# A change to a kernel

A Trainium2 kernel in Tile. Each change is traced through the code before it is run; then its result is given, and at the end why.

## The inputs

From the reference program:

~~~python
D_MODEL = 1024
BATCH = 1
SEQ = 512
DEPTH = 1
SSD_EXPAND = 2
SSD_D_INNER = SSD_EXPAND * D_MODEL
SSD_HEAD_DIM = 64
SSD_N_HEADS = SSD_D_INNER // SSD_HEAD_DIM
SSD_N_GROUPS = 4
SSD_HEADS_PER_GROUP = SSD_N_HEADS // SSD_N_GROUPS
SSD_D_STATE = 128
SSD_CONV_WIDTH = 4
SSD_CHUNK = 128
SSD_CONV_DIM = SSD_D_INNER + 2 * SSD_N_GROUPS * SSD_D_STATE
DT_MIN = 1e-3
DT_MAX = 1e-1
SC_WIDTH = D_MODEL
SC_CONV_WIDTH = 3
N_BRANCHES = 2
D_FF = 2816
FFN_CONV_WIDTH = 3
EPS = 1e-6
IN_SPLIT_SIZES = (SSD_D_INNER, SSD_CONV_DIM, SSD_N_HEADS,
                  SC_WIDTH, SC_WIDTH, SC_WIDTH, N_BRANCHES * D_MODEL)
D_IN_PROJ = sum(IN_SPLIT_SIZES)
HEAD_DIM = 64
MIX_WIDTH = D_MODEL
FOURIER_WIDTH = MIX_WIDTH // 2
ATTN_WIDTH = MIX_WIDTH - FOURIER_WIDTH
N_FOURIER_GROUPS = FOURIER_WIDTH // HEAD_DIM
N_SLOTS = ATTN_WIDTH // HEAD_DIM
DILATED_CONFIGS = ((128, 1), (512, 4), (2048, 16))
N_CFG = len(DILATED_CONFIGS)
N_ATTN_HEADS = N_SLOTS * N_CFG
NORM_EPS = 1e-6
def setup_inputs(seed=0):
    out = dict(first_inputs(seed))
    for name, value in second_inputs(seed + 1).items():
        if name != "x":
            out[name + "_2"] = value
    return out
def setup_inputs(seed=0):
    import zlib
    import numpy as np
    out = dict(_drawn_inputs(seed))
    spreads = {}
    factors = {'mix_post_g': 3.247,
     'ssd_conv_b': 8.0,
     'ssd_d': 4.335,
     'ssd_norm_g': 5.893,
     'ffn_pre_g': 2.853,
     'ffn_post_g': 3.795,
     'ffn_conv_b': 6.899,
     'norm_w_2': 6.819,
     'q_norm_w_2': 8.0,
     'k_norm_w_2': 8.0}
    for name, (base, spread) in spreads.items():
        noise = np.random.default_rng([zlib.crc32(name.encode()), seed]).standard_normal(out[name].shape)
        drawn = base * np.exp(spread * noise) if base else spread * noise
        out[name] = __import__('jax').numpy.asarray(drawn.astype(out[name].dtype))
    for name, factor in factors.items():
        out[name] = (out[name] * factor).astype(out[name].dtype)
    return out
~~~

## The kernel

This version passes the check below. Parts that the changes do not touch are left out, as marked.

~~~python
from contextlib import ExitStack
import concourse.bass as bass
import concourse.tile as tile
from concourse import mybir
from concourse._compat import with_exitstack
F32 = mybir.dt.float32
F32R = mybir.dt.float32r
I32 = mybir.dt.int32
AF = mybir.ActivationFunctionType
ALU = mybir.AluOpType
AX = mybir.AxisListType
S = 512
D = 1024
EPS = 1e-6
DI = 2048
NH = 32
DFF = 2816
KFF = DFF // 128
O_XBC = 2048
O_DT = 5120
O_SC = 5152
O_GT = 8224
@with_exitstack
def hybrid_fourier_attention_kernel(ctx: ExitStack, tc: tile.TileContext, A: dict, out: bass.AP):
# ... lines 25 to 28 left out
    cst = ctx.enter_context(tc.tile_pool(name="cst", bufs=1))
    wp = ctx.enter_context(tc.tile_pool(name="wp", bufs=2))
    hp = ctx.enter_context(tc.tile_pool(name="hp", bufs=1))
    pp = ctx.enter_context(tc.tile_pool(name="pp", bufs=2, space=bass.MemoryType.PSUM))
    sp = ctx.enter_context(tc.tile_pool(name="sp", bufs=4))
    def psum(tag):
        return pp.tile([128, 512], F32, tag=tag, bufs=4 if tag == "mm" else 2, name=tag)
    def mm(ps, l, r, start, stop):
        nc.tensor.matmul(ps, l, r, start=start, stop=stop)
    def mm3(ps, a, b, start=True, stop=True):
        mm(ps, a[0], b[0], start, False)
        mm(ps, a[0], b[1], False, False)
        mm(ps, a[1], b[0], False, stop)
    def act(o, i, f=AF.Copy, **kw):
        return nc.scalar.activation(out=o, in_=i, func=f, **kw)
    def tt(o, a, b, op):
        return nc.vector.tensor_tensor(out=o, in0=a, in1=b, op=op)
    def ts(o, a, s1, op0, s2=None, op1=None):
        if op1 is None:
            nc.vector.tensor_scalar(out=o, in0=a, scalar1=s1, scalar2=None, op0=op0)
        else:
            nc.vector.tensor_scalar(out=o, in0=a, scalar1=s1, scalar2=s2, op0=op0, op1=op1)
    def stt(o, a, s, b, op0, op1):
        nc.vector.scalar_tensor_tensor(out=o, in0=a, scalar=s, in1=b, op0=op0, op1=op1)
    MUL, ADD, SUB = ALU.mult, ALU.add, ALU.subtract
    ALL = slice(None)
    def split(src, h, l, scale=None):
        if scale is None:
            return act(h, src), tt(l, src, h.bitcast(F32), SUB)
        else:
            act(h, src, scale=scale)
            stt(l, src, scale, h.bitcast(F32), MUL, SUB)
    def cut(p, *ix):
        return tuple(t[ix] for t in p)
    def pair(pool, shape, tag, bufs=1):
        return (pool.tile(shape, F32R, tag=tag + "h", name=tag + "h", bufs=bufs),
                pool.tile(shape, F32R, tag=tag + "l", name=tag + "l", bufs=bufs))
    def rsqrt(v, w):
        t = lambda nm, dt=F32: sp.tile([128, w], dt, tag=f"rs_{nm}{w}", name=nm, bufs=4 if w == 1 else 1)
        y0 = t("y0", I32)
        ts(y0, v.bitcast(I32), -0.5, MUL, float(0x5F3759DF), ADD)
        y = y0.bitcast(F32)
        for last in (False, True):
            a, z, p = t("a"), t("z"), t("p")
            if w == 1:
                stt(z, y, v, y, MUL, MUL)
            else:
                tt(a, y, y, MUL)
                tt(z, a, v, MUL)
            yn = t("y1" if last else "ym")
            if last:
                ts(p, z, -0.5, MUL, 1.5, ADD)
                tt(yn, p, y, MUL)
            else:
                r = t("r")
                ts(p, z, 0.375, MUL, -1.25, ADD)
                tt(r, p, z, MUL)
                stt(yn, r, 1.875, y, ADD, MUL)
            y = yn
        return y
    def rrms(ss, n, w):
        v = sp.tile([128, w], F32, tag=f"rs_v{w}", name="v", bufs=4 if w == 1 else 1)
        ts(v, ss, 1.0 / n, MUL, EPS, ADD)
        return rsqrt(v, w)
    def rrms2(sa, sb):
        t = lambda nm: sp.tile([128, 1], F32, tag=f"rr_{nm}", name=nm)
        v, q, y, z, p, r = (t(n) for n in "vqyzpr")
        if sa is None:
            e = eps
        else:
            e = t("e")
            ts(e, sa, D * EPS, ADD)
        act(q, sb, AF.Sqrt, bias=e)
        tt(v, sb, e, ADD)
        nc.vector.reciprocal(out=y, in_=q)
        stt(z, y, v, y, MUL, MUL)
        ts(p, z, -0.5 * D ** 0.5, MUL, 1.5 * D ** 0.5, ADD)
        tt(r, p, y, MUL)
        return r
    def wraw(w, c0, nc_, k0, nk):
        raw = wp.tile([128, nk, nc_], F32, tag="wr", name="wr")
        nc.sync.dma_start(
            out=raw, in_=w[k0 * 128:(k0 + nk) * 128, c0:c0 + nc_].rearrange("(k p) c -> p k c", p=128))
        return raw
    def wsub(raw):
        sh = [128, raw.shape[1], raw.shape[2]]
        h = wp.tile(sh, F32R, tag="wh", name="wh", bufs=4)
        l = wp.tile(sh, F32R, tag="wl", name="wl", bufs=4)
        split(raw, h, l)
        return (h, l)
    def proj_n(ps, wc, hT, sl=ALL, k0=0):
        nk = wc[0].shape[1]
        for k in range(nk):
            mm3(ps, cut(wc, ALL, k), cut(hT, ALL, k0 + k, sl), k == 0, k == nk - 1)
    def units_n(w, c0, n, hT, fin, k0=0, nk=8, l0=0, tag="mm"):
        box = {}
        per = min(2048 // (nk * 128), n)
        def unit(i):
            if i % per == 0:
                box["raw"] = wraw(w, c0 + i * 128, min(per, n - i) * 128, k0, nk)
            o = (i % per) * 128
            wc = wsub(box["raw"][:, :, o:o + 128])
            ps = psum(tag)
            proj_n(ps, wc, hT, k0=l0)
            fin(i, ps)
        return [lambda i=i: unit(i) for i in range(n)]
    def units_s(w, c0, lhs, fin, first=None, late=None):
        box = {}
        wd = 256 if first else 512
        per = 1024 // wd
        def unit(o, st):
            if st == 0 and o == 0 and first:
                box["w"] = first
            elif st == 0:
                raws = [wraw(w, c0 + o, wd, k0, 2 * per) for k0 in range(0, 8, 2 * per)]
                with after(late):
                    box["w"] = [wsub(r[:, i:i + per]) for r in raws for i in (0, per)]
            ps = psum("mm")
            for k in range(8):
                mm3(ps[:, 0:wd], cut(lhs, ALL, k, slice(st * 128, st * 128 + 128)), cut(box["w"][k // per], ALL, k % per),
                    k == 0, k == 7)
            fin(slice(o, o + wd), st, ps[:, 0:wd])
        return [lambda o=o, st=st: unit(o, st) for o in range(0, 512, wd) for st in range(4)]
    def after(ins):
        stack = ExitStack()
        for i in ins or []:
            stack.enter_context(tc.issue_after(i))
        return stack
    def weave(main, side):
        done = 0
        for i, m in enumerate(main):
            m()
            upto = (i + 1) * len(side) // len(main)
            while done < upto:
                side[done]()
                done += 1
        for f in side[done:]:
            f()
    ident = cst.tile([128, 128], F32, name="ident")
    ones = cst.tile([128, 128], F32, name="ones")
    nc.vector.memset(ones, 1.0)
    eps = cst.tile([128, 1], F32, name="eps")
    nc.vector.memset(eps, D * EPS)
    NCA, NCB, NCC, NCD = 120, 120, 88, 88
    cols = cst.tile([128, NCA + NCB + NCC + NCD], F32, name="cols")
    def v128(ap):
        return ap.rearrange("(t p) -> t p", p=128)
    def load_cols(parts, c0, n):
        st = sp.tile([128, 128], F32, tag="colst", name="colst", bufs=2)
        r = 0
        for ap, cnt in parts:
            nc.sync.dma_start(out=st[r:r + cnt, :], in_=ap)
            r += cnt
        def put():
            ps = psum("tr")
            nc.tensor.transpose(ps[:, 0:n], st[0:n, :], ident[0:n, 0:n])
            nc.vector.tensor_copy(cols[:, c0:c0 + n], ps[:, 0:n])
        return put
    C_MG, C_AB, C_SCW, C_SG, C_QW, C_KW = 0, 8, 56, 80, 96, 108
    C_CW = NCA
    C_CB = C_CW + 96
    C_FW = NCA + NCB
    C_FW2 = NCA + NCB + NCC
    C_FB = C_FW2 + 44
    def col(i, n=1):
        return cols[:, i:i + n]
    hT = (hp.tile([128, 8, S], F32R, tag="hh", name="hh"), hp.tile([128, 8, S], F32R, tag="hl", name="hl"))
    c_col = cst.tile([128, 8], F32, name="c_col")
    sds = ExitStack()
    sd = sds.enter_context(tc.tile_pool(name="sd", bufs=1))
    start = ExitStack()
    s0 = start.enter_context(tc.tile_pool(name="s0", bufs=1))
    crow = s0.tile([8, 128], F32, name="crow")
    xt = [s0.tile([128, D], F32, tag=f"x{st}", name=f"x{st}") for st in range(4)]
    sc_segs = [O_SC + D, O_SC + 2 * D, O_SC]
    raw_a, raw_w = {}, {}
    def load_x(st):
        nc.sync.dma_start(out=xt[st], in_=x_d[st * 128:(st + 1) * 128, :])
    def load_ada(k):
        t = raw_a[k] = s0.tile([128, 8, 256], F32, tag="adar", name="adar", bufs=3)
        for i, c0 in ((0, D), (1, 0)):
            nc.sync.dma_start(
                out=t[:, :, i * 128:(i + 1) * 128],
                in_=ada_w[:, c0 + k * 128:c0 + (k + 1) * 128].rearrange("(k p) c -> p k c", p=128))
    def load_w0(k):
        t = raw_w[k] = s0.tile([128, 768], F32, tag="w0r", name="w0r", bufs=3)
        for i, c0 in enumerate(sc_segs):
            nc.sync.dma_start(out=t[:, i * 256:(i + 1) * 256], in_=w_in[k * 128:(k + 1) * 128, c0:c0 + 256])
    def norm_x(st):
        sq = s0.tile([128, D], F32, tag="sq", name="sq")
        ss = sp.tile([128, 1], F32, tag="ss", name="ss")
        act(sq, xt[st], AF.Square, accum_out=ss)
        return rrms2(None, ss)
    def ada_sum(k):
        accs = [s0.tile([128, 256], F32, tag=f"ada{i}", name=f"acc{i}", bufs=2) for i in range(2)]
        for j in range(8):
            a = accs[j % 2]
            if j < 2:
                ts(a, raw_a[k][:, j, :], c_col[:, j:j + 1], MUL)
            else:
                stt(a, raw_a[k][:, j, :], c_col[:, j:j + 1], a, MUL, ADD)
        tt(accs[0], accs[0], accs[1], ADD)
        return accs[0]
    ab1 = sp.tile([128, 8], F32, tag="ab1", name="ab1", bufs=1)
    pss = [psum("mm") for _ in range(4)] + [psum("aux") for _ in range(2)]
    mod = sp.tile([128, 16], F32, tag="mod", name="mod", bufs=1)
    w0, pts = [], {}
    def split_w0(k):
        wc = pair(s0, [128, 768], "w0", 3)
        act(wc[0], raw_w[k])
        nc.gpsimd.tensor_tensor(out=wc[1], in0=raw_w[k], in1=wc[0].bitcast(F32), op=SUB)
        w0.append(wc)
    def turn_x(k, sts=range(4)):
        if k not in pts:
            pts[k] = psum("tr")
        for st in sts:
            nc.tensor.transpose(pts[k][:, st * 128:(st + 1) * 128], xt[st][:, k * 128:(k + 1) * 128], ident)
    def mod_k(k, acc):
        ps = psum("tr")
        for i in range(2):
            mm(ps[:, i:i + 1], acc[:, i * 128:(i + 1) * 128], ones[:, 0:1], True, True)
        ts(mod[:, 2 * k:2 * k + 1], ps[:, 0:1], ab1[:, k:k + 1], ADD, col(C_MG + k), MUL)
        tt(mod[:, 2 * k + 1:2 * k + 2], ps[:, 1:2], col(C_AB + k), ADD)
    def h_k(k):
        sb = dict(scale=mod[:, 2 * k:2 * k + 1], bias=mod[:, 2 * k + 1:2 * k + 2])
        pt = pts.pop(k)
        act(hT[0][:, k, :], pt, AF.Identity, **sb)
        hf = s0.tile([128, S], F32, tag="hf", name="hf", bufs=2)
        act(hf, pt, AF.Identity, **sb)
        return lambda: tt(hT[1][:, k, :], hf, hT[0][:, k, :].bitcast(F32), SUB)
    with tc.manual_schedule(engines={mybir.EngineType.DVE, mybir.EngineType.Activation}):
        nc.sync.dma_start(out=crow, in_=A["c"].rearrange("o (t p) -> (o t) p", p=128))
        nc.sync.dma_start(out=ident, in_=A["ident"])
        for st in range(2):
            load_x(st)
        load_ada(0)
        load_x(2)
        put = load_cols(
            [(v128(A["mix_pre_g"][0]), 8), (v128(A["ada_b"][0]), 48),
             (A["sc_conv_w"][0].rearrange("k (t p) -> (k t) p", p=128), 24),
             (v128(A["ssd_norm_g"][0]), 16), (A["q_norm_w_2"].rearrange("(t h) d -> t (h d)", h=2), 12),
             (A["k_norm_w_2"].rearrange("(t h) d -> t (h d)", h=2), 12)], 0, NCA)
        load_x(3)
        load_w0(0)
        load_ada(1)
        load_w0(1)
        cps = psum("tr")
        nc.tensor.transpose(cps[:, 0:8], crow, ident[0:8, 0:8])
        act(c_col, cps[:, 0:8], AF.Silu)
        r = [norm_x(st) for st in range(2)]
        for st in range(2):
            act(xt[st], xt[st], scale=r[st])
        turn_x(0, (0, 1))
        acc = ada_sum(0)
        r = norm_x(2)
        ts(xt[2], xt[2], r, MUL)
        put()
        ts(ab1, col(C_AB + 8, 8), 1.0, ADD)
        mod_k(0, acc)
        r = norm_x(3)
        ts(xt[3][:, 0:256], xt[3][:, 0:256], r, MUL)
        turn_x(0, (2, 3))
        split_w0(0)
        low = h_k(0)
        act(xt[3][:, 256:], xt[3][:, 256:], scale=r)
        acc = ada_sum(1)
        low()
        split_w0(1)
        turn_x(1)
        mod_k(1, acc)
        h_k(1)()
    def next_k(k):
        load_ada(k)
        load_w0(k)
        split_w0(k)
        turn_x(k)
        mod_k(k, ada_sum(k))
        h_k(k)()
    def proj_k(k):
        for i, ps in enumerate(pss):
            mm3(ps, cut(w0[k], ALL, slice(i * 128, i * 128 + 128)), cut(hT, ALL, k), k == 0, k == 7)
    for k in range(8):
        if k < 6:
            next_k(k + 2)
        proj_k(k)
    start.close()
    scs = ExitStack()
    scp = scs.enter_context(tc.tile_pool(name="scp", bufs=2, side="right", reuse_waits="tile"))
    scT = pair(scp, [128, 8, S], "scT")
    load_cols([(A["ssd_conv_w"][0].rearrange("k (t p) -> (k t) p", p=128), 96), (v128(A["ssd_conv_b"][0]), 24)],
              NCA, NCB)()
    load_cols([(A["ffn_conv_w"][0, 0:2].rearrange("k (t p) -> (k t) p", p=128), 88)], NCA + NCB, NCC)()
    load_cols([(v128(A["ffn_conv_w"][0, 2]), 44), (v128(A["ffn_conv_b"][0]), 44)], NCA + NCB + NCC, NCD)()
    ymix_d = tc.dram_tile([D, S], F32, name="ymix_d")
    gate_d = tc.dram_tile([D, S], F32, name="gate_d")
    mod_d = tc.dram_tile([4, D], F32, name="mod_d")
    arow_d = tc.dram_tile([1, 128 * 128], F32, name="arow_d")
    def sc_tile(j, cs, ph, pb):
        t = scp.tile([128, S], F32, tag="sct", name="sct")
        tt(t, ph, cs, MUL)
        a = scp.tile([128, S], F32, tag="sca", name="sca")
        act(a, t, scale=col(C_SCW + 16 + j))
        stt(a[:, 1:], t[:, :S - 1], col(C_SCW + 8 + j), a[:, 1:], MUL, ADD)
        stt(a[:, 2:], t[:, :S - 2], col(C_SCW + j), a[:, 2:], MUL, ADD)
        tt(a, pb, a, MUL)
        split(a, scT[0][:, j, :], scT[1][:, j, :])
    def sc_evac(pc):
        cs = scp.tile([128, S], F32, tag="cs", name="cs", bufs=3)
        act(cs, pc)
        return cs
    for j in range(2):
        sc_tile(j, sc_evac(pss[j]), pss[2 + j], pss[4 + j])
    main = []
    box = {}
    for jp in range(1, 4):
        def fc(i, ps):
            box["c", i] = sc_evac(ps)
        def fh(i, ps):
            box["h", i] = ps
        def fb(i, ps, jp=jp):
            sc_tile(jp * 2 + i, box["c", i], box["h", i], ps)
        main += units_n(w_in, O_SC + D + jp * 256, 2, hT, fc)
        main += units_n(w_in, O_SC + 2 * D + jp * 256, 2, hT, fh)
        main += units_n(w_in, O_SC + jp * 256, 2, hT, fb)
    for jp in range(4):
        def fg(i, ps):
            t2 = scp.tile([128, S], F32, tag="cs", name="t2", bufs=3)
            act(t2, ps, AF.Tanh, scale=0.5)
            box["g", i] = t2
        def fy(i, ps, jp=jp):
            ym = scp.tile([128, S], F32, tag="sct", name="ym")
            stt(ym, box["g", i], 1.0, ps, ADD, MUL)
            r0 = (jp * 2 + i) * 128
            nc.sync.dma_start(out=ymix_d[r0:r0 + 128, :], in_=ym)
        main += units_n(w_in, O_GT + D + jp * 256, 2, hT, fg)
        main += units_n(A["w_sc_out"][0], jp * 256, 2, scT, fy)
    adas = ExitStack()
    adp = adas.enter_context(tc.tile_pool(name="adp", bufs=1, reuse_waits="tile"))
    one_r = adp.tile([128, 1], F32R, name="one_r")
    act(one_r, ones[:, 0:1])
    def ada_row(r, part, half, gain, one):
        c0 = part * D + half * 512
        sl = slice(half * 512, half * 512 + 512)
        acc = adp.tile([128, 512], F32, tag="ada", name="acc1", bufs=2)
        for k0 in (0, 4):
            raw = adp.tile([128, 4, 512], F32, tag="adr", name="adr", bufs=2)
            nc.sync.dma_start(
                out=raw, in_=ada_w[k0 * 128:(k0 + 4) * 128, c0:c0 + 512].rearrange("(k p) c -> p k c", p=128))
            for k in range(4):
                if k0 + k == 0:
                    ts(acc, raw[:, 0, :], c_col[:, 0:1], MUL)
                else:
                    stt(acc, raw[:, k, :], c_col[:, k0 + k:k0 + k + 1], acc, MUL, ADD)
        row = adp.tile([1, 2, 512], F32, tag="row", name="row")
        nc.sync.dma_start(out=row[:, 0, :], in_=A["ada_b"][:, c0:c0 + 512])
        if gain is not None:
            nc.sync.dma_start(out=row[:, 1, :], in_=gain[:, sl])
        ps = psum("aux")
        parts = pair(adp, [128, 512], "ads")
        split(acc, *parts)
        for i in range(2):
            mm(ps[0:1, :], one_r, parts[i], i == 0, i == 1)
        tt(row[:, 0, :], ps[0:1, :], row[:, 0, :], ADD)
        if gain is not None:
            stt(row[:, 0, :], row[:, 0, :], 1.0 if one else 0.0, row[:, 1, :], ADD, MUL)
        nc.sync.dma_start(out=mod_d[r:r + 1, sl], in_=row[:, 0, :])
    side = []
    for r, (part, gain, one) in enumerate(
            ((2, A["mix_post_g"], False), (3, None, False), (4, A["ffn_pre_g"], True), (5, A["ffn_post_g"], False))):
        for half in range(2):
            side.append(lambda r=r, part=part, half=half, gain=gain, one=one: ada_row(r, part, half, gain, one))
    triu = sd.tile([128, 128], F32, name="triu")
    dbc = sd.tile([128, NH], F32, name="dbc")
    N1 = lambda nm: sd.tile([128, 128], F32, name=nm)
    dt, acs, dcs, eac, cdk = (N1(n) for n in ("dt", "acs", "dcs", "eac", "cdk"))
    def dt_all(i, pdt):
        dtp = adp
        nc.sync.dma_start(out=triu, in_=A["triu"])
        nc.sync.dma_start(out=dbc, in_=A["ssd_d"].broadcast_to([128, NH]))
        dtb = dtp.tile([32, 1], F32, name="dtb")
        nc.sync.dma_start(out=dtb, in_=A["ssd_dt_bias"].rearrange("o h -> h o"))
        alog = dtp.tile([128, NH], F32, name="alog")
        nc.sync.dma_start(out=alog, in_=A["ssd_a_log"].broadcast_to([128, NH]))
        dtT = dtp.tile([32, S], F32, name="dtT")
        ts(dtT, pdt[0:32, :], dtb, ADD)
        pt = psum("tr")
        for c in range(4):
            nc.tensor.transpose(pt[:, c * 32:(c + 1) * 32], dtT[:, c * 128:(c + 1) * 128], ident[0:32, 0:32])
        ptv = pt[:, 0:128]
        N2 = lambda nm: dtp.tile([128, 128], F32, name=nm)
        rl, nx, e, den, tq, t2, pl, adt, arow, alast = (
            N2(n) for n in ("rl", "nx", "sp_e", "den", "tq", "tq2", "pl", "adt", "arow", "alast"))
        ts(rl, ptv, 0.0, ALU.max)
        ts(nx, ptv, 0.0, ALU.min)
        stt(nx, nx, 2.0, ptv, MUL, SUB)
        act(e, nx, AF.Exp)
        ts(den, e, 2.0, ADD)
        nc.vector.reciprocal(out=den, in_=den)
        tt(tq, e, den, MUL)
        tt(t2, tq, tq, MUL)
        ts(pl, t2, 1.0 / 17, MUL, 1.0 / 15, ADD)
        for n in (13, 11, 9, 7, 5, 3, 1):
            tt(pl, pl, t2, MUL)
            ts(pl, pl, 1.0 / n, ADD)
        tt(pl, pl, tq, MUL)
        stt(dt, pl, 2.0, rl, MUL, ADD)
        ea = dtp.tile([128, NH], F32, name="ea")
        act(ea, alog, AF.Exp)
        v3 = lambda t: t.rearrange("p (c h) -> p c h", c=4)
        tt(v3(adt), v3(dt), ea.unsqueeze(1).to_broadcast([128, 4, NH]), MUL)
        ts(adt, adt, -1.0, MUL)
        pa = psum("tr")
        mm(pa[:, 0:128], triu, adt, True, True)
        mm(pa[:, 128:256], ones, adt, True, True)
        mm(pa[:, 256:384], adt, triu, True, True)
        nc.vector.tensor_copy(acs, pa[:, 0:128])
        nc.vector.tensor_copy(alast, pa[:, 128:256])
        nc.vector.tensor_copy(arow, pa[:, 256:384])
        nc.sync.dma_start(out=arow_d.rearrange("o (r l) -> (o r) l", l=128), in_=arow)
        tt(dcs, alast, acs, SUB)
        act(dcs, dcs, AF.Exp)
        act(eac, acs, AF.Exp)
        act(cdk, alast, AF.Exp)
    main += units_n(w_in, O_DT, 1, hT, dt_all)
    weave(main[:6], [])
    weave(main[6:-3], side)
    for f in main[-3:]:
        f()
    scs.close()
    adas.close()
    acc_s = ExitStack()
    accp = acc_s.enter_context(tc.tile_pool(name="accp", bufs=1, side="right", reuse_waits="tile"))
    yacc = accp.tile([128, 8, S], F32, name="yacc")
    ssd = ExitStack()
    s1 = ssd.enter_context(tc.tile_pool(name="s1", bufs=1, reuse_waits="tile"))
    def hb(t, c, g):
        return t[:, c * 32 + g * 8:c * 32 + g * 8 + 8].unsqueeze(2).to_broadcast([128, 8, 64])
    def h8(t):
        return t.rearrange("p (h d) -> p h d", h=8)
    def conv_silu(ps, t, a):
        act(a, ps, AF.Identity, scale=col(C_CW + 72 + t), bias=col(C_CB + t))
        for j in (1, 2, 3):
            stt(a[:, j:], ps[:, :S - j], col(C_CW + (3 - j) * 24 + t), a[:, j:], MUL, ADD)
        act(a, a, AF.Silu)
        return a
    def transposes(src):
        ps = psum("tr")
        for c in range(4):
            nc.tensor.transpose(ps[:, c * 128:(c + 1) * 128], src[:, c * 128:(c + 1) * 128], ident)
        return ps
    G = [dict() for _ in range(4)]
    def xs_units(g):
        def fin(i, ps):
            if i == 0:
                G[g]["xs"] = s1.tile([128, 4, 512], F32, tag="xs", name="xs", bufs=2)
            a = conv_silu(ps, g * 4 + i, s1.tile([128, S], F32, tag="cv", name="cv", bufs=3))
            act(G[g]["xs"][:, :, i * 128:(i + 1) * 128], transposes(a).rearrange("p (c n) -> p c n", c=4))
        return units_n(w_in, O_XBC + g * 512, 4, hT, fin)
    def bc_units(g):
        def fb(i, ps):
            bT = conv_silu(ps, 16 + g, s1.tile([128, S], F32, tag="bT", name="bT", bufs=2))
            G[g]["B"] = bT
            G[g]["Bn"] = pair(s1, [128, S], "Bn")
            split(transposes(bT), *G[g]["Bn"])
        def fc(i, ps):
            G[g]["C"] = conv_silu(ps, 20 + g, s1.tile([128, S], F32, tag="cT", name="cT", bufs=1))
            G[g]["Cp"] = pair(s1, [128, S], "Cp")
            split(G[g]["C"], *G[g]["Cp"])
        return units_n(w_in, O_XBC + DI + g * 128, 1, hT, fb) + units_n(w_in, O_XBC + DI + 512 + g * 128, 1, hT, fc)
    def z_units(g):
        def fin(sl, st, ps):
            z = s1.tile([128, 512], F32, tag="z", name="z", bufs=5)
            act(z, ps, AF.Silu)
            G[g].setdefault("z", []).append(z)
        return units_s(w_in, g * 512, hT, fin)
    def ssd_steps(g):
        q = G[g]
        st_ = {}
        def scores():
            ps = psum("aux")
            for c in range(4):
                sl = slice(c * 128, (c + 1) * 128)
                mm(ps[:, sl], q["B"][:, sl], q["C"][:, sl], True, True)
            q["scm"] = s1.tile([128, 4, 128], F32, tag="scm", name="scm")
            tt(q["scm"], ps.rearrange("p (c l) -> p c l", c=4), triu.unsqueeze(1).to_broadcast([128, 4, 128]), MUL)
            q["ss"] = sp.tile([128, 4], F32, tag="ss4", name="ss4", bufs=2)
        def prep(c):
            m = s1.tile([128, 8, 128], F32, tag="m", name="m", bufs=2)
            r0 = (c * 32 + g * 8) * 128
            nc.sync.dma_start(out=m.rearrange("p h l -> p (h l)"), in_=arow_d[:, r0:r0 + 1024].broadcast_to([128, 1024]))
            for h in range(8):
                ci = c * 32 + g * 8 + h
                ts(m[:, h, :], m[:, h, :], acs[:, ci:ci + 1], SUB, 0.0, ALU.min)
            act(m, m, AF.Exp)
            tt(m, m, q["scm"][:, c, :].unsqueeze(1).to_broadcast([128, 8, 128]), MUL)
            xd = s1.tile([128, 512], F32, tag="xd", name="xd", bufs=2)
            tt(h8(xd), h8(q["xs"][:, c, :]), hb(dt, c, g), MUL)
            st_[c] = m, xd
        def states(c):
            xdd = s1.tile([128, 512], F32, tag="xdd", name="xdd")
# ... lines 529 to 533 left out
            new = s1.tile([128, 512], F32, tag="state", name="state", bufs=2)
# ... lines 535 to 542 left out
        def out_y(c):
# ... lines 544 to 548 left out
            y = s1.tile([128, 512], F32, tag="y", name="y", bufs=2)
            tt(h8(y), h8(q["xs"][:, c, :]), dbc[:, g * 8:g * 8 + 8].unsqueeze(2).to_broadcast([128, 8, 64]), MUL)
            tt(y, yd, y, ADD)
            if c:
                yo = psum("aux")
                mm3(yo, cut(q["Cp"], ALL, slice(c * 128, (c + 1) * 128)), st_["sp"])
                yt = s1.tile([128, 512], F32, tag="yt", name="yt")
# ... lines 556 to 561 left out
        def norm():
            r = rrms(q["ss"], 512, 4)
            for c in range(4):
                ts(q["z"][c], q["z"][c], r[:, c:c + 1], MUL)
            q["yT"] = pair(accp, [128, 4, S], "yT")
        def out_t(i):
            pt = psum("tr")
            for c in range(4):
                nc.tensor.transpose(pt[:, c * 128:(c + 1) * 128], q["z"][c][:, i * 128:(i + 1) * 128], ident)
            split(pt, q["yT"][0][:, i, :], q["yT"][1][:, i, :], col(C_SG + g * 4 + i))
# ... lines 572 to 580 left out
        def fin(n, ps):
            if g == 0:
                act(yacc[:, n, :], ps)
            else:
                tt(yacc[:, n, :], ps, yacc[:, n, :], ADD)
        box = {}
        def unit(n):
            if n % 4 == 0:
                box["raw"] = wraw(A["w_ssd_out"][0], n * 128, 512, g * 4, 4)
            if n % 2 == 0:
                o = (n % 4) * 128
                box["w"] = wsub(box["raw"][:, :, o:o + 256])
            ps = psum("mm")
            for k in range(4):
                mm3(ps, cut(box["w"], ALL, k, slice((n % 2) * 128, (n % 2) * 128 + 128)), cut(G[g]["yT"], ALL, k),
                    k == 0, k == 3)
            fin(n, ps)
        return [lambda n=n: unit(n) for n in range(8)]
    def gate_units(n0, nn):
        def fin(n, ps):
            t1 = s1.tile([128, S], F32, tag="cv", name="t1g", bufs=3)
            act(t1, ps, AF.Tanh, scale=0.5)
            nc.sync.dma_start(out=gate_d[(n0 + n) * 128:(n0 + n + 1) * 128, :], in_=t1)
        return units_n(w_in, O_GT + n0 * 128, nn, hT, fin)
# ... lines 605 to 616 left out
    gr = grs.enter_context(tc.tile_pool(name="gr", bufs=1, reuse_waits="tile"))
    def row_tile(pool, ap, nm):
        t = pool.tile([128, D], F32, tag=nm, name=nm, bufs=1)
        nc.sync.dma_start(out=t, in_=ap.broadcast_to([128, D]))
        return t
    mixs = ExitStack()
    mp = mixs.enter_context(tc.tile_pool(name="mp", bufs=2, reuse_waits="tile"))
# ... lines 624 to 626 left out
    f1 = [mp.tile([128, 512], F32, tag=f"f{st}", name=f"f{st}", bufs=1) for st in range(4)]
    po = [psum("mm") for _ in range(4)]
    box = {}
    for n in range(8):
# ... lines 631 to 637 left out
        t1 = mp.tile([128, S], F32, tag="t1", name="t1r")
        nc.sync.dma_start(out=t1, in_=gate_d[n * 128:(n + 1) * 128, :])
        ym = mp.tile([128, S], F32, tag="ym", name="ymr")
        nc.sync.dma_start(out=ym, in_=ymix_d[n * 128:(n + 1) * 128, :])
        py = psum("aux")
# ... lines 643 to 649 left out
        for st in range(4):
            mm3(po[st], cut(mixT, ALL, n, slice(st * 128, st * 128 + 128)), cut(box["v"], ALL, n % 2), n == 0, n == 7)
    for st in range(4):
# ... lines 653 to 656 left out
    def new_hT(nm):
        return (hp.tile([128, 8, S], F32R, tag="hh", name=nm + "h"), hp.tile([128, 8, S], F32R, tag="hl", name=nm + "l"))
    def second_half(op, W, k0, lhs, f, part, load, gg, store, a, b, dst, ahead, scratch):
# ... lines 660 to 662 left out
        for st in range(4):
            xr = op.tile([128, D], F32, tag="xr", name="xr", bufs=3)
            load(xr, st)
            xrs.append(xr)
            ss = op.tile([128, 2], F32, tag=f"ss{st}", name=f"ss{st}")
# ... lines 668 to 671 left out
        def go(w, st, k):
            mm3(pss[st], cut(lhs[k], ALL, slice(st * 128, st * 128 + 128)), w, k == 0, k == nk - 1)
# ... lines 674 to 684 left out
        def head(st):
# ... lines 686 to 696 left out
            s3 = sp.tile([128, 2], F32, tag="s3", name="s3")
            xa = op.tile([128, D], F32, tag="xa", name="xa", bufs=2)
# ... lines 699 to 705 left out
        def tail(st, xa, s3):
            r = rrms2(s3[:, 0:1], s3[:, 1:2])
            sc = slice(st * 128, (st + 1) * 128)
            for h in range(2):
                sl = slice(h * 512, h * 512 + 512)
                if b is None:
                    ts(xa[:, sl], xa[:, sl], r, MUL)
                else:
                    stt(xa[:, sl], xa[:, sl], r, b[:, sl], MUL, ADD)
# ... lines 715 to 721 left out
        for st in range(4):
# ... lines 723 to 727 left out
    fw = fws.enter_context(tc.tile_pool(name="fw", bufs=1, side="right", reuse_waits="tile"))
    wcs0 = {}
    w_up, w_down = A["w_up"][0], A["w_down"][0]
    def ffn_ahead():
        for i, c0 in enumerate((0, DFF)):
            raw = wraw(w_up, c0, 256, 0, 8)
            for j in range(2):
                wcs0[i, j] = pair(fw, [128, 8, 128], f"w{i}{j}")
                split(raw[:, :, j * 128:(j + 1) * 128], *wcs0[i, j])
    with tc.tile_pool(name="op1", bufs=1, side="right", reuse_waits="tile") as op:
        ends = second_half(op, A["w_o"][0], 0, [cut(mixT, ALL, k) for k in range(8)], f1, None,
                    lambda t, st: nc.sync.dma_start(out=t, in_=x_d[st * 128:(st + 1) * 128, :]), gg1,
                    lambda t, st: nc.sync.dma_start(out=x1_d[st * 128:(st + 1) * 128, :], in_=t), a2, sh2, h2T, ffn_ahead,
                    lambda i: mp.tile([128, S], F32, tag=("t1", "ym")[i], name="sc"))
    mixs.close()
    ff = ExitStack()
    fp = ff.enter_context(tc.tile_pool(name="fp", bufs=2, reuse_waits="tile"))
    part = [[fp.tile([128, 512], F32, tag=f"pt{st}{h}", name=f"pt{st}{h}", bufs=1) for st in range(4)] for h in range(2)]
    def conv3(ps, t, nm):
        a = fp.tile([128, S], F32, tag=nm, name=nm)
        act(a, ps, AF.Identity, scale=col(C_FW2 + t), bias=col(C_FB + t))
        stt(a[:, 1:], ps[:, :S - 1], col(C_FW + 44 + t), a[:, 1:], MUL, ADD)
        stt(a[:, 2:], ps[:, :S - 2], col(C_FW + t), a[:, 2:], MUL, ADD)
        return a
    def perm(t):
        return t.rearrange("p (i a b) -> p b a i", a=4, b=4)
    def bai(t):
        return t.rearrange("p (b a i) -> p b a i", a=4, b=4)
# ... lines 756 to 758 left out
    KA = 12
    def ffn_pair(n, pg, pv):
        ga = conv3(pg, n, "ga")
        act(ga, ga, AF.Silu)
        va = conv3(pv, KFF + n, "va")
        tt(ga, ga, va, MUL)
        f = pair(fp, [128, S], "fT", KA)
        act(bai(f[0]), perm(ga))
        tt(bai(f[1]), perm(ga), bai(f[0].bitcast(F32)), SUB)
        fT.append(f)
    for jp in range(KFF // 2):
        order = ((0, 0), (0, 1), (1, 0), (1, 1))
        ps = {}
# ... lines 772 to 813 left out
        for st in range(4):
# ... lines 815 to 817 left out
    for st in range(4):
        tt(part[0][st], pss[st], part[0][st], ADD)
    hnT = new_hT("hn")
    def load_x1(t, b):
        v = x1_d.rearrange("(i a b) d -> b a i d", a=4, b=4)
        nc.sync.dma_start(out=t, in_=v[b])
    qws = ExitStack()
    qw = qws.enter_context(tc.tile_pool(name="qw", bufs=1, side="right", reuse_waits="tile"))
    wq0 = []
    def q_ahead():
        raw = wraw(A["w_in_2"], 1024, 256, 0, 8)
        for j in range(2):
            wq0.append(pair(qw, [128, 4, 256], f"wq{j}"))
            split(raw[:, j * 4:j * 4 + 4], *wq0[j])
    with tc.tile_pool(name="op2", bufs=1, side="right", reuse_waits="tile") as op:
        ends = second_half(op, w_down, KA, fT[KA:], part[0], part[1], load_x1, gg2,
                    lambda t, st: nc.sync.dma_start(out=x2_d[st * 128:(st + 1) * 128, :], in_=t), nw, None, hnT, q_ahead,
                    lambda i: fp.tile([128, S], F32, tag=("ga", "va")[i], name="sc"))
# ... lines 836 to 838 left out
    a0 = ctx.enter_context(tc.tile_pool(name="a0", bufs=1, reuse_waits="tile"))
    wqk = a0.tile([128, 24], F32, name="wqk")
    act(wqk[:, 0:12], col(C_QW, 12), scale=0.125)
    nc.vector.tensor_copy(wqk[:, 12:24], col(C_KW, 12))
    aqs = ExitStack()
    aq = aqs.enter_context(tc.tile_pool(name="aq", bufs=1, reuse_waits="tile"))
    ff32 = a0.tile([128, 4, S], F32, name="ff32")
    stat = [a0.tile([128, 4, 2, 4, 2], F32, name=f"st{c}") for c in range(3)]
    st0 = a0.tile([128, 4, 4, 4], F32, name="st0p")
# ... lines 848 to 851 left out
    def qk_units(c, n, cell):
        nm = "qk"[n]
        def fin(sl, st, ps):
            h0, nh = sl.start // 64, (sl.stop - sl.start) // 64
            if h0 == 0:
                if st == 0:
                    cell["n" + nm] = []
                    cell["s" + nm] = a0.tile([128, 32], F32, tag="ssq", name="ssq", bufs=2)
                cell["n" + nm].append(aq.tile([128, 512], F32, tag="qn", name="qn" + nm, bufs=8))
            act(cell["n" + nm][st][:, sl], ps)
            sq = aq.tile([128, 512], F32, tag="sq", name="sq", bufs=2)
            act(sq[:, sl], ps, AF.Square)
            o = st * 8 + h0
            nc.vector.tensor_reduce(out=cell["s" + nm][:, o:o + nh], in_=sq[:, sl].rearrange("p (h d) -> p h d", h=nh), axis=AX.X, op=ADD)
        kw = dict(first=wq0, late=ends[3]) if c == n == 0 else {}
        return units_s(w2, 1024 + n * 1536 + c * 512, hnT, fin, **kw)
    def qk_steps(c, n, cell):
        nm = "qk"[n]
        def norm():
            r = rrms(cell["s" + nm], 64, 32)
            for st in range(4):
                t = cell["n" + nm][st]
                tt(h8(t), h8(t), r[:, st * 8:st * 8 + 8].unsqueeze(2).to_broadcast([128, 8, 64]), MUL)
            cell[nm] = []
        def tr(p):
            pt = psum("tr")
            for st in range(4):
                nc.tensor.transpose(pt[:, st * 128:(st + 1) * 128], cell["n" + nm][st][:, p * 128:(p + 1) * 128], ident)
            d = aq.tile([128, S], F32, tag=f"{nm}T", name=f"{nm}T", bufs=6)
            w = wqk[:, n * 12 + c * 4 + p:n * 12 + c * 4 + p + 1]
            if c == 0:
                act(perm(d), bai(pt), scale=w)
            else:
                act(d, pt, scale=w)
            cell[nm].append(d)
        return [norm] + [lambda p=p: tr(p) for p in range(4)]
    def v_units(c, cell):
        def fin(sl, st, ps):
            if st == 0:
                if c == 0:
                    cell["vt"] = [aq.tile([128, 512], F32, tag="qn", name="vt", bufs=8) for _ in range(4)]
                else:
                    cell["v"] = av.tile([128, 5, 512], F32, tag="v", name="v", bufs=2)
            act(cell["vt"][st] if c == 0 else cell["v"][:, st, :], ps)
            if c == 0:
                dv = v_d.rearrange("(i a b) n -> b a i n", a=4, b=4)
                nc.sync.dma_start(out=dv[st], in_=cell["vt"][st])
                if st == 3:
                    v = cell["v"] = av.tile([128, 5, 512], F32, tag="v", name="v", bufs=2)
# ... lines 901 to 906 left out
    def attn_steps(c, cell):
        W = 256 if c == 0 else 128
        nb = 512 // W
        box = {}
        def span(b):
            return 64 if c == 0 and b == 0 else 0, 192 if c == 0 and b == 3 else W
        def scores(p, b0):
            if b0 == 0:
                box["bias", p] = av.tile([128, 2 * W], F32, tag="bias", name="bias", bufs=2)
# ... lines 916 to 927 left out
        def bank(p, e, b0):
# ... lines 929 to 931 left out
            P_ = av.tile([128, 512], F32, tag="P", name="P", bufs=4)
            for j in range(nb):
# ... lines 934 to 940 left out
                nc.vector.tensor_tensor_reduce(
                    out=P_[:, sl], in0=ps[:, sl], in1=bias[:, e * W + lo:e * W + hi],
                    scale=-1.0, scalar=3.0e38, op0=ADD, op1=ALU.min, accum_out=nm)
                act(P_[:, sl], P_[:, sl], AF.Exp, scale=-1.0, bias=nm, accum_out=stat[c][:, p, 1, b0 + j, e:e + 1])
            box[p, e, b0] = P_
        def turn(p, e, b0):
            P_ = box.pop((p, e, b0))
            PT = av.tile([128, 512], F32, tag="PT", name="PT", bufs=2)
# ... lines 949 to 959 left out
        def pv(p, b0):
            v, po = cell["v"], box["po", p]
            PT = [turn(p, e, b0) for e in range(2)]
            n = W // 128
            for j in range(nb):
                b = b0 + j
                for i in range(n):
                    pc = (j * n + i) * 128
                    for e in range(2):
                        h = 2 * p + e
                        mm(po[e * 64:e * 64 + 64, b * 128:b * 128 + 128], v[:, b + i, h * 64:h * 64 + 64],
                           PT[e][:, pc:pc + 128], i == 0, i == n - 1)
        def fin(p):
            o = av.tile([128, 512], F32, tag="o", name="o", bufs=2)
            if c == 0:
                act(bai(o), perm(box["po", p]))
            else:
                act(o, box["po", p])
            if c < 2:
                nc.sync.dma_start(out=o_d[c, p], in_=o)
            else:
                cell["o", p] = o
        def stats(p):
            nc.sync.dma_start(out=s0_d[p].rearrange("(b q) (s e) -> q s b e", b=4, s=2), in_=stat[0][:, p])
            nc.sync.dma_start(out=st0[:, p], in_=s0_d[p].rearrange("(i a b) j -> a i b j", a=4, b=4))
        at = [(p, b0) for p in range(4) for b0 in range(0, 4, nb)]
# ... lines 986 to 1004 left out
    def weights(p):
        f3 = lambda nm: a0.tile([128, 4, 2], F32, tag=nm, name=nm, bufs=2)
# ... lines 1007 to 1010 left out
        ws = a0.tile([128, 3, 4, 2], F32, tag="wc", name="wc", bufs=2)
# ... lines 1012 to 1019 left out
        wn = a0.tile([128, 2, 3, 4], F32, tag="wn", name="wn", bufs=2)
# ... lines 1021 to 1024 left out
        wr = a0.tile([24, 128], F32, tag="wrow", name="wrow", bufs=2)
        nc.vector.tensor_copy(wr, pt[0:24, 0:128])
        nc.sync.dma_start(out=w_d[p], in_=wr)
        t = wb[p] = av.tile([128, 3, 512], F32, tag="wb", name="wb")
# ... lines 1029 to 1031 left out
    def combine(p):
        os_ = []
        for c in range(2):
            o = av.tile([128, 512], F32, tag=f"ol{c}", name=f"ol{c}")
# ... lines 1036 to 1044 left out
        yT2[4 + p] = tuple(aq.tile([128, S], F32R, tag=nm + "T", name="ya" + nm, bufs=6) for nm in "qk")
# ... lines 1046 to 1048 left out
    fo = fos.enter_context(tc.tile_pool(name="fo", bufs=1, reuse_waits="tile"))
    H = 258
    fbox = {}
    def fourier_tables():
        dft = fo.tile([64, 128], F32, name="dft")
        nc.sync.dma_start(out=dft, in_=A["dft_c"])
        wfo = fo.tile([64, 8, 64], F32, name="wfo")
        nc.sync.dma_start(out=wfo, in_=A["w_fourier_2"].rearrange("g c d -> c g d"))
        tb = fo.tile([128, 2, 2, H], F32, name="tb")
        nc.sync.dma_start(out=tb, in_=A["dft_s"].rearrange("(k p) t h -> p t k h", p=128))
        alt = fo.tile([1, H], F32, name="alt")
        nc.sync.dma_start(out=alt, in_=A["dft_alt"])
        mf = fo.tile([128, 4, 2, 128], F32, name="mf")
        nc.gpsimd.memset(mf, 0.0)
        for t in range(2):
# ... lines 1064 to 1067 left out
            od = fo.tile([64, 4, 64], F32, tag="od", name="od", bufs=2)
# ... lines 1069 to 1071 left out
    def fourier_fold(i, ps):
        un = fo.tile([128, S], F32, tag="un", name="un", bufs=2)
        act(perm(un), bai(ps))
        ue = fo.tile([128, 384], F32, tag="ue", name="ue", bufs=2)
        uo = fo.tile([128, 256], F32, tag="uo", name="uo", bufs=2)
        rev = un[:, 511:256:-1]
        tt(ue[:, 1:256], un[:, 1:256], rev, ADD)
        tt(uo[:, 1:256], un[:, 1:256], rev, SUB)
        nc.gpsimd.memset(uo[:, 0:1], 0.0)
        nc.vector.tensor_copy(ue[:, 0:1], un[:, 0:1])
        nc.vector.tensor_copy(ue[:, 256:384], un[:, 256:384])
        fbox[i] = (ue, uo)
    def fourier_steps(i):
        def ch():
# ... lines 1086 to 1092 left out
            ve = fo.tile([128, 384], F32, tag="ve", name="ve", bufs=1)
            vo = fo.tile([128, 256], F32, tag="vo", name="vo", bufs=1)
# ... lines 1095 to 1097 left out
        def sq():
# ... lines 1099 to 1106 left out
            o = fo.tile([128, H], F32, tag="fo_o", name="fo_o", bufs=1)
# ... lines 1108 to 1122 left out
    av = aqs.enter_context(tc.tile_pool(name="av", bufs=1, reuse_waits="tile"))
    yp = ctx.enter_context(tc.tile_pool(name="yp", bufs=1, side="right", reuse_waits="tile"))
# ... lines 1125 to 1133 left out
    def silu2(o, ps):
        act(o, ps, AF.Tanh, scale=0.5)
        stt(o, o, 1.0, ps, ADD, MUL)
    def fg(i, ps):
        g = yp.tile([128, S], F32, tag="gs", name="gs", bufs=4)
        silu2(g, ps)
        yT2["g", i] = g
    def ff_(i, ps):
        g = yp.tile([128, S], F32, tag="gf", name="gf", bufs=1)
        silu2(g, ps)
        tt(bai(g), bai(g), perm(ff32[:, i, :]), MUL)
        yT2[i] = tuple(aq.tile([128, S], F32R, tag="qn", name="yf", bufs=8) for _ in range(2))
        split(g, *yT2[i], 0.5)
    weave(units_n(w2, 5632, 4, hnT, fg) + units_n(w2, 512, 4, hnT, ff_), attn_steps(2, cells[2]))
    op = ctx.enter_context(tc.tile_pool(name="op3", bufs=1, side="right", reuse_waits="tile"))
    ov = out.rearrange("o (i a b) d -> b a (o i) d", a=4, b=4)
    for half in range(2):
        raws = [wraw(A["w_out_2"], half * 512, 512, k0, 4) for k0 in (0, 4)]
        wcs = [wsub(raws[k // 2][:, (k % 2) * 2:(k % 2) * 2 + 2]) for k in range(4)]
        for st in range(4):
# ... lines 1154 to 1156 left out
            xr = op.tile([128, 512], F32, tag="xo", name="xo", bufs=3)
# ... lines 1158 to 1167 left out
    time = (16 * i + 4 * a + b).reshape(-1)
# ... lines 1169 to 1181 left out
    same = (tp[None, :] % 16) == (tp[:, None] % 16)
# ... lines 1183 to 1187 left out
_INS = ["x", "c", "ada_w", "ada_b", "mix_pre_g", "mix_post_g", "w_in", "ssd_conv_w", "ssd_conv_b",
# ... lines 1189 to 1191 left out
def kernel(**inputs):
# ... lines 1193 to 1199 left out
    for name, a in given.items():
        arrays[f"in_{name}_dram"] = a
        args[name] = nc.dram_tensor(f"in_{name}_dram", a.shape, mybir.dt.from_np(a.dtype), kind="ExternalInput").ap()
    o = nc.dram_tensor("out_0_dram", (1, S, D), F32, kind="ExternalOutput").ap()
# ... lines 1204 to 1208 left out
~~~

## The check

Each version is built for the chip and then run in the instruction-level simulator with its race detector on. The run must end, and the outputs must be finite and agree with the reference within bounds. A version can fail by a data race, a semaphore race, a deadlock, NaN or inf, wrong values, a read of memory that it has not written, or a refusal by the build. The simulator fills memory that was never written with NaN and refuses most reads of bytes that still belong to an earlier tile. Tile gives a tile its slot at its first write; tiles of one tag take their slots in the order in which the code first writes them, while other ready work may be reordered; a deadlock over slots is found when the kernel is built.

## Change 1, to the kernel above

~~~diff
--- before.py
+++ after.py
@@ -243,10 +243,12 @@
             pts[k] = psum("tr")
         for st in sts:
             nc.tensor.transpose(pts[k][:, st * 128:(st + 1) * 128], xt[st][:, k * 128:(k + 1) * 128], ident)
-    def mod_k(k, acc):
+    def lanes(acc):
         ps = psum("tr")
         for i in range(2):
             mm(ps[:, i:i + 1], acc[:, i * 128:(i + 1) * 128], ones[:, 0:1], True, True)
+        return ps
+    def mod_k(k, ps):
         ts(mod[:, 2 * k:2 * k + 1], ps[:, 0:1], ab1[:, k:k + 1], ADD, col(C_MG + k), MUL)
         tt(mod[:, 2 * k + 1:2 * k + 2], ps[:, 1:2], col(C_AB + k), ADD)
     def h_k(k):
@@ -280,29 +282,30 @@
             act(xt[st], xt[st], scale=r[st])
         turn_x(0, (0, 1))
         acc = ada_sum(0)
-        r = norm_x(2)
-        ts(xt[2], xt[2], r, MUL)
         put()
+        ps = lanes(acc)
+        r = [norm_x(st) for st in (2, 3)]
         ts(ab1, col(C_AB + 8, 8), 1.0, ADD)
-        mod_k(0, acc)
-        r = norm_x(3)
-        ts(xt[3][:, 0:256], xt[3][:, 0:256], r, MUL)
+        mod_k(0, ps)
+        for st in (2, 3):
+            ts(xt[st][:, 0:256], xt[st][:, 0:256], r[st - 2], MUL)
         turn_x(0, (2, 3))
         split_w0(0)
         low = h_k(0)
-        act(xt[3][:, 256:], xt[3][:, 256:], scale=r)
+        for st in (2, 3):
+            act(xt[st][:, 256:], xt[st][:, 256:], scale=r[st - 2])
         acc = ada_sum(1)
         low()
         split_w0(1)
         turn_x(1)
-        mod_k(1, acc)
+        mod_k(1, lanes(acc))
         h_k(1)()
     def next_k(k):
         load_ada(k)
         load_w0(k)
         split_w0(k)
         turn_x(k)
-        mod_k(k, ada_sum(k))
+        mod_k(k, lanes(ada_sum(k)))
         h_k(k)()
     def proj_k(k):
         for i, ps in enumerate(pss):
~~~

### Trace

1. Hunks in order.
 - Hunk 1: `mod_k` is split. `lanes(acc)` takes one `psum("tr")` tile, runs two matmuls into columns 0 and 1 and returns it; `mod_k(k, ps)` keeps the two DVE operations that write `mod`.
 - Hunk 2a: `put()` moves ahead of the norms; `ps = lanes(acc)` follows it; `norm_x(2)` and `norm_x(3)` run back to back ahead of `ab1` and `mod_k(0, ps)`.
 - Hunk 2b: `xt[2]` is now scaled as `xt[3]` was, columns 0:256 on DVE and 256:1024 on ACT.
 - Hunk 2c: `mod_k(1, lanes(acc))` and, in `next_k`, `mod_k(k, lanes(ada_sum(k)))`.
 - Touched: PSUM tag "tr" (two slots), `sp` tags `ss` and `rr_*` (four slots), `s0` tags `sq`, `ada0`, `ada1`, tiles `xt[2]`, `xt[3]`, `mod`, `ab1`. No shape or pool size changes.

2. "tr" slots, first-write order. Old: `cps`, `pts[0]`, put, mod 0, `pts[1]`, mod 1. New: `cps`, `pts[0]` (from `turn_x(0, (0, 1))`), put, lanes 0, `pts[1]`, lanes 1. The order is the same. By hand:
 - `cps` takes slot 0 and `pts[0]` slot 1.
 - put needs slot 0, released by `act(c_col, cps[:, 0:8], AF.Silu)`, which stands first on ACT.
 - lanes 0 needs slot 0 again, released by `nc.vector.tensor_copy(cols[:, c0:c0 + n], ps[:, 0:n])`.
 - `pts[1]` needs lanes 0 gone, hence the two reads in `mod_k(0, ps)`.
 - lanes 1 needs `pts[0]` gone, hence the two `act` reads in `h_k(0)`.
 Each releasing operation stands earlier in the code than its waiter.

3. Can the fixed DVE and ACT orders, with the longer life of lanes 0, close a cycle? Between the lanes 0 write and its reader, DVE runs two `rrms2` bodies and `ab1`.
 - DVE from `turn_x(0, (0, 1))` on: `ada_sum(0)`, put copy, five operations for norm 2, five for norm 3, `ab1`, two `mod` operations, `ts` on `xt[2]` and `xt[3]`, `ada_sum(1)`, `low()`, two `mod` operations, the subtraction in `h_k(1)()`.
 - ACT: Square 2, Sqrt 2, Square 3, Sqrt 3, the `split_w0(0)` copy, two Identity reads of `pts[0]`, two scalings of columns 256:1024, the `split_w0(1)` copy, two Identity reads of `pts[1]`.
 - The norms' ACT operations need only `xt[2]`, `xt[3]` loaded, the `eps` memset and earlier ACT work. None needs "tr".
 - `h_k(0)` on ACT needs PE `turn_x(0, (2, 3))`, which needs the two DVE `ts` operations, which follow `mod_k(0, ps)`, whose inputs are lanes 0, `ab1` and the columns that put's copy fills. `turn_x(0, (2, 3))` writes on in `pts[0]` and needs no new slot.
 - ACT's later scalings need only `r`. The chain always points backwards, so no cycle closes.

4. DMA: `mod_k(0)` now stands behind norm 3 and so behind `load_x(3)`. Could that load wait on something behind `mod_k(0)`? `xt` has a tag per row tile, `f"x{st}"`, first written by the load itself. Loads issued before it in code use fresh slots: `adar` slot 1 of 3, `crow`, `ident`, and `colst` one of 2. Closed: the load waits on no DVE work.

5. `sp` slots for the norms. `rrms2(None, ss)` makes `v, q, y, z, p, r`, tags `rr_v` to `rr_r`, four slots each; the `e` tile is not made because `e = eps`. Norms 0, 1, 2 and 3 take slots 0 to 3, so both members of the new list `r` are alive together with no reuse. `ss` also has four. `sq` has one slot: Square 3 follows Square 2 on one engine, nothing reads `sq`, and norms 0 and 1 already follow each other so. Closed by `sp = ctx.enter_context(tc.tile_pool(name="sp", bufs=4))`.

6. Are all columns of `xt[2]` scaled once, before being transposed?
 - k = 0 reads columns 0:128 and k = 1 reads 128:256; both are covered by `ts(xt[st][:, 0:256], xt[st][:, 0:256], r[st - 2], MUL)` ahead of `turn_x(0, (2, 3))` and `turn_x(1)`.
 - k = 2 reads 256:384 and k = 7 reads 896:1024, covered by `act(xt[st][:, 256:], xt[st][:, 256:], scale=r[st - 2])`, traced before any `next_k`.
 - 256 + 768 = 1024, with no overlap and no gap. Indexes: `r[0]` is row tile 2 and `r[1]` row tile 3. The first `r` list is used only by the row 0 and 1 scaling, before reassignment.

7. Race on `xt[2]`: DVE writes 0:256 in place while ACT writes 256:1024, disjoint bytes. Both follow Square 2, which read the whole row, through `accum_out=ss`, Sqrt and the DVE chain to `r`. The Trainium skill says a DVE read directly after a DVE write with no wait can be stale; here Tile traces `r` as a tile and emits the needed waits. Closed.

8. Operands. A `[128, 1]` fp32 `r` as a `tensor_scalar` scalar and as an ACT scale matches the earlier `act(xt[st], xt[st], scale=r[st])`. `lanes` uses the same fp32 `acc` and `ones`. Both matmuls have start=True in one bank; the second clears only written bits, not column 0's data, as the Trainium skill's PSUM page states, and neither column accumulates later. Each `mod` operation has at most one PSUM tensor input.

9. Who writes what `mod_k(0, ps)` reads: `ab1` from `ts(ab1, col(C_AB + 8, 8), 1.0, ADD)` after `put()`; `col(C_MG)` and `col(C_AB)` from `put()`; `ps[:, 0:2]` from lanes 0. All precede it. Could lanes 0 overwrite put's bank early? It receives that slot only after the copy that releases put's tile.

10. Name `ps` in the outer function: does it hold a slot longer or shadow a free name? `cps` is also an outer name kept throughout, and its slot still turns over, since release depends on accessors. Printed helpers bind their own `ps`. Closed for the printed lines.

11. `ada0`/`ada1`, two slots each: acc 0 is read by lanes 0, acc 1 takes the second pair, and acc 2 in `next_k(2)` needs lanes 0 done. In `next_k`, `lanes(ada_sum(k))` evaluates `ada_sum` before `psum("tr")`, as the old call did, so the last trip, k = 7, is instruction for instruction the old one.

12. Weighing: no step left a fault. The riskiest new access is lanes 0's bank held across both norms; it closes because those norms and `turn_x(0, (2, 3))` need no "tr" slot and `pts[1]` comes only after `mod_k(0, ps)`. The forecast is a pass, with a changed head schedule.

Verdict before the run: it passes the check (chance of passing: 94 in 100).

### Result

The version passed the check.

## Why change 1 passed

A near version deadlocked:

~~~text
DeadlockException: Deadlock detected!
Tile tr_179 (needed by I-180, InstMatmult from kernel.py::184) is waiting for a slot of tag 'tr' (without tag= or offset=, a tile's tag is its name) of pool 'pp' (bufs=2); all of that tag's slots are held by tr_162, tr_176.
Tile adar_367 (needed by I-368, InstDMACopy from kernel.py::210) is waiting for a slot of tag 'adar' (without tag= or offset=, a tile's tag is its name) of pool 's0' (bufs=3); all of that tag's slots are held by adar_120, adar_259, adar_313.
[cut]
~~~

From that version to this one:

~~~diff
--- before.py
+++ after.py
@@ -282,6 +282,7 @@
             act(xt[st], xt[st], scale=r[st])
         turn_x(0, (0, 1))
-        ps = lanes(ada_sum(0))
+        acc = ada_sum(0)
         put()
+        ps = lanes(acc)
         r = [norm_x(st) for st in (2, 3)]
         ts(ab1, col(C_AB + 8, 8), 1.0, ADD)
~~~

The place that could break is tag "tr", which has two slots because `psum` gives `bufs=4 if tag == "mm" else 2`. In this version `put()` stands before `ps = lanes(acc)`. `cps` leaves its slot after the Silu, `put()` takes it and frees it with its `tensor_copy` into `cols`, and lanes 0 takes it next. `pts[0]` holds the other slot throughout.

The near version wrote lanes 0 first. Its message names tr_179, needed by a matmult, with both slots held by tr_162 and tr_176. Counted in the printed kernel, line 184 is put's `nc.tensor.transpose`, so tr_179 is put's tile; the two holders are `pts[0]` and lanes 0, the only order the printed code gives. Lanes 0 is freed by `mod_k(0, ps)`, which reads `col(C_MG)` and `col(C_AB)`, filled by put's copy, and `ab1`, computed from columns that the copy fills. `pts[0]` is freed by `h_k(0)`, which reads `mod`. So put waited for slots that only its own result could free.

The adar line is likely a consequence: by creation order adar_120 would be the tile of k = 1, whose `ada_sum(1)` stands behind put's copy on DVE. The deciding rule, two slots taken in first-write order and kept until the last reader, comes from the code, the check's text and the message.

On a chip. No chip run of this version is shown, and a pass in the simulator leaves that open.

The trace in hindsight. The forecast was right. Step 2 decided it: it counted the slots by hand, with put's copy releasing the slot that lanes 0 takes, and step 9 added that `mod_k(0, ps)` reads what `put()` writes. Together they contain the near version's cycle, though step 12 names only the norms, `turn_x(0, (2, 3))` and `pts[1]` and leaves out put's place before lanes 0. The recounts hold: five DVE operations per norm, four `sp` slots for four norms, 256 + 768 = 1024. No step rested on left-out lines. The pass settles in the check the doubts of steps 3, 4 and 7 about cycles, loads and the shared row tiles.

To carry over. When a change moves a PSUM tile's first write away from its reader, list the tag's tiles in first-write order and check that no tile written between them needs a slot that is freed only by a reader depending on that tile's own result.
